# A change to a kernel

A Trainium2 kernel in raw Bass. Each change is traced through the code before it is run; then its result is given, and at the end why.

## The inputs

From the reference program:

~~~python
D_MODEL = 1024
BATCH = 1
SEQ = 256
DEPTH = 2
D_CONV = D_MODEL // 2
D_POOL = D_MODEL // 2
CONV_K = 31
POOL_WINDOWS = (2, 4, 8, 16)
N_POOL_GROUPS = len(POOL_WINDOWS)
POOL_GROUP = D_POOL // N_POOL_GROUPS
POOL_OUT_GROUP = D_MODEL // N_POOL_GROUPS
N_BRANCHES = 2
D_IN = 2 * D_CONV + D_POOL + N_BRANCHES * D_MODEL
N_EXPERT_GROUPS = 4
EXPERTS_PER_GROUP = 8
N_EXPERTS = N_EXPERT_GROUPS * EXPERTS_PER_GROUP
TOP_K = 2
D_EXPERT = D_MODEL // 4
N_MOD = 6
EPS = 1e-6
HEAD_DIM = 64
DIFF_HEADS = 4
DIFF_VDIM = 2 * HEAD_DIM
SB_HEADS = 8
DIFF_WIDTH = DIFF_HEADS * DIFF_VDIM
SB_WIDTH = SB_HEADS * HEAD_DIM
MIX_WIDTH = DIFF_WIDTH + SB_WIDTH
DIFF_QK = DIFF_HEADS * 2 * HEAD_DIM
SB_QK = SB_HEADS * HEAD_DIM
IN_WIDTH = 2 * DIFF_QK + DIFF_WIDTH + 2 * SB_QK + SB_WIDTH
Q_BLOCK = 128
PEER_HEADS = 8
N_KEYS = 128
N_EXPERTS_2 = N_KEYS * N_KEYS
PEER_TOPK = 16
HALF_Q = 128
QUERY_DIM = 2 * HALF_Q
TOKEN_CHUNK = 128
DEEPNORM_ALPHA = (2.0 * DEPTH) ** 0.25
LN_EPS = 1e-5
def setup_inputs(seed=0):
    out = dict(first_inputs(seed))
    for name, value in second_inputs(seed + 1).items():
        if name != "x":
            out[name + "_2"] = value
    return out
def setup_inputs(seed=0):
    import zlib
    import numpy as np
    out = dict(_drawn_inputs(seed))
    spreads = {}
    factors = {'conv_b': 3.312,
     'conv_ln_g': 2.701,
     'conv_ln_b': 4.582,
     'b_conv_out': 3.813,
     'b_router_group': 4.485,
     'b_router_expert': 4.693,
     'subln_g_2': 5.442}
    for name, (base, spread) in spreads.items():
        noise = np.random.default_rng([zlib.crc32(name.encode()), seed]).standard_normal(out[name].shape)
        drawn = base * np.exp(spread * noise) if base else spread * noise
        out[name] = __import__('jax').numpy.asarray(drawn.astype(out[name].dtype))
    for name, factor in factors.items():
        out[name] = (out[name] * factor).astype(out[name].dtype)
    return out
~~~

## The kernel

This version passes the check below. Parts that the changes do not touch are left out, as marked.

~~~python
import math
from contextlib import ExitStack
import concourse.bass as bass
import numpy as np
from concourse import mybir
F32 = mybir.dt.float32
BF16 = mybir.dt.bfloat16
F32R = mybir.dt.float32r
U32 = mybir.dt.uint32
I32 = mybir.dt.int32
ALU = mybir.AluOpType
ACT = mybir.ActivationFunctionType
AX = mybir.AxisListType
P = 128
D = 1024
T = 256
L = 2
KC = D // P
TH = T // P
CK = 31
DCONV = 512
CC = DCONV // P
# ... lines 23 to 25 left out
TOP = 2
EPS1, EPS2 = 1e-6, 1e-5
HD = 64
DH, SH = 4, 8
PH, PTOP, NK = 8, 16, 128
# ... lines 31 to 34 left out
SLOTS = 3
TILE = 2048
# ... lines 37 to 40 left out
J_CONV = J_POOL + POOL_T
J_OUT = J_CONV + CONV_T
# ... lines 43 to 49 stand in the diff
J_U = J_KEY + KEY_T
J_V = J_U + U_T
TILES2 = J_V + U_T
TILES = L * (TILES1 + TILES2)
LIN2_T = IN2_T + WO_T + WQ_T
# ... lines 55 to 61 stand in the diff
MOE_ORDER = []
for _p in range(MOE_PAIRS + 1):
# ... lines 64 to 66 left out
MOE_ROUNDS = len(MOE_ORDER) // MOE_SLOTS
AT_TOKEN, AT_WEIGHT, AT_EXPERT, AT_N = 0, 1, 2, 32
# ... lines 69 to 72 left out
ADA_SLOTS = 4
ADA_STEP = 2
assert ADA_GROUPS * 4 * ADA_N == 6 * D
# ... lines 76 to 81 stand in the diff
UN_WO, UN_WQ, UN_SC, UN_U = 12, 16, 24, 32
UNITS2 = UN_U + U_T
# ... lines 84 to 86 left out
def columns(parts):
    at, out = 0, {}
# ... lines 89 to 92 left out
COL1, NCOL1 = columns([("norm_g", KC), ("b_ada", 6 * KC), ("conv_w", CC * CK), ("conv_b", CC),
                       ("ln_g", CC), ("ln_b", CC), ("b_out", KC), ("pool_scale", KC), ("ffn_g", KC),
                       ("router_w", KC * NR), ("router_b", NR)])
COL2, NCOL2 = columns([("subln_g", 1), ("keep", 1), ("lambda_init", 1), ("ln1_g", KC), ("ln1_b", KC),
                       ("ln2_g", KC), ("ln2_b", KC), ("lam_q", 2 * HD), ("lam_k", 2 * HD)])
COLC, NCOLC = columns([("final_g", KC), ("c", KC)])
def program(nc, w_ada, wstream, w_moe, x_in, params1, params2, consts, inv_count, out):
    ctx = ExitStack()
    with ctx:
        def sb(name, shape, dt=F32):
            return ctx.enter_context(nc.sbuf_tensor(name, shape, dt))
        def sem(name):
            return ctx.enter_context(nc.semaphore(name))
        slot = [sb(f"slot{i}", [P, TILE]) for i in range(SLOTS)]
        w_hi = [sb(f"w_hi{i}", [P, HALF], F32R) for i in range(2)]
        w_lo = [sb(f"w_lo{i}", [P, HALF], F32R) for i in range(2)]
        arena = sb("arena", [P, NK, T])
        xT = sb("xT", [P, KC, T])
        iota = sb("iota", [P, 2 * T])
        ident = sb("ident", [P, P])
# ... lines 113 to 140 stand in the diff
        act_lo = [x_parts[:, 1, b, :] for b in range(2)]
        def par(t, cols, name):
# ... lines 143 to 146 left out
        def flat(at, n):
            return arena[:, at:at + n, :].rearrange("p a b -> p (a b)")
# ... lines 149 to 159 left out
        PPAD = [flat(77 + 5 * i, 5)[:, 0:CC * (T + 16)].rearrange("p (c t) -> p c t", c=CC) for i in range(4)]
        PLD = area(97, 4)
# ... lines 162 to 170 left out
        PICK = flat(16, 8).rearrange("p (q h s) -> p q h s", q=TOP, h=TH)
        XS = flat(24, 18).rearrange("p (k s) -> p k s", k=KC)
# ... lines 173 to 179 stand in the diff
        Y_HI, Y_LO = w_lo[0], w_lo[1]
        DQ, DK, SQT, SKT = area(0, 4), area(4, 4), area(8, 4), area(12, 4)
        DV = flat(16, 4).rearrange("p (h n) -> p h n", h=TH)
        SV = flat(20, 4).rearrange("p (h n) -> p h n", h=TH)
# ... lines 184 to 186 left out
        ATT = [area(40 + i, 1) for i in range(2)]
# ... lines 188 to 198 left out
        LN_STD, LN_SCALE, LN_SHIFT = (flat(8, 1)[:, 40 + 8 * i:42 + 8 * i] for i in range(3))
# ... lines 200 to 219 left out
        acc = ctx.enter_context(nc.psum_tensor("acc", [P, 4, 512], F32))
        duo = ctx.enter_context(nc.psum_tensor("duo", [P, 2, 512], F32))
        lin = [ctx.enter_context(nc.psum_tensor(f"lin{i}", [P, 512], F32))[:, :] for i in range(LB - 1)]
# ... lines 223 to 229 left out
        slot_free = [sem(f"slot_free{i}") for i in range(SLOTS)]
# ... lines 231 to 249 left out
        values_done = sem("values_done")
        lin_free = sem("lin_free")
        stat_in, stat_out = sem("stat_in"), sem("stat_out")
        var_ready, std_ready = sem("var_ready"), sem("std_ready")
        h_ready = sem("h_ready")
# ... lines 255 to 261 stand in the diff
        tok_turned, tok_hi, tok_lo = sem("tok_turned"), sem("tok_hi"), sem("tok_lo")
# ... lines 263 to 269 stand in the diff
        y_lo_ready, spread_done = sem("y_lo_ready"), sem("spread_done")
# ... lines 271 to 275 left out
        sc_done, smax_ready, e_ready = sem("sc_done"), sem("smax_ready"), sem("e_ready")
        att_ready, tr_done, tr_out = sem("att_ready"), sem("tr_done"), sem("tr_out")
# ... lines 278 to 281 left out
        spv_done, spv_hi, mixt_hi = sem("spv_done"), sem("spv_hi"), sem("mixt_hi")
# ... lines 283 to 290 stand in the diff
        final_ready, stored = sem("final_ready"), sem("stored")
# ... lines 292 to 300 left out
        def _(sp):
# ... lines 302 to 308 left out
            def block1_tile(l, j):
                s = j % SLOTS
                turn = l * (TILES1 // SLOTS) + j // SLOTS
                sp.wait_ge(slot_free[s], turn + 1)
                sp.dma_start(slot[s][:, :], wstream[turn * SLOTS + s]).then_inc(w_loaded[s], 16)
            def stream(first, n):
                with sp.Fori(0, n) as i:
                    for s in range(SLOTS):
                        sp.wait_ge(slot_free[s], first + i + 1)
                        sp.dma_start(slot[s][:, :], wstream[(first + i) * SLOTS + s]).then_inc(w_loaded[s], 16)
# ... lines 319 to 328 stand in the diff
                for n in range(first, first + ADA_SLOTS):
                    ada_tile(n)
                for j in range(SLOTS, TILES1):
                    block1_tile(l, j)
                    at = first + ADA_SLOTS + ADA_STEP * (j - SLOTS)
                    for n in range(at, min(at + ADA_STEP, last)):
                        ada_tile(n)
# ... lines 336 to 353 stand in the diff
            pool.dma_start(xT[:, :, :], x_in[:, :, :]).then_inc(x_loaded, 16)
            pool.dma_start(par1[:, 0:NCOL1], params1[0]).then_inc(par1_loaded, 16)
            pool.dma_start(invc[:, :, :], inv_count[:, :, :]).then_inc(inv_loaded, 16)
# ... lines 357 to 408 left out
        def _(pe):
# ... lines 410 to 419 left out
            def linear(count, j, rhs, unit, base_unit):
# ... lines 421 to 428 left out
                last.then_inc(slot_free[j % SLOTS], 1)
            for s in range(SLOTS):
                pe.sem_inc(slot_free[s], 1)
            for s in range(MOE_SLOTS):
                pe.sem_inc(moe_free[s], 1)
            pe.sem_inc(half_done, 2)
# ... lines 435 to 441 stand in the diff
            zero_row = zeros[:, 0:1].to_broadcast([P, 512])
# ... lines 443 to 445 left out
            def close_acc(done):
                for b in range(4):
                    last = mm(acc[:, b, :], zeros[:, :], zero_row, start=False, stop=True)
                last.then_inc(done, 1)
            def half_tile(rings, c, j0, pairs, outs, closed, x_low=None, x_first=False):
                pe.wait_ge(hi_ready, pairs * 2 + c + 1)
                hi, lo = w_hi[c % 2], w_lo[c % 2]
                def add(out_, w, x, start, stop):
                    a, b = (x, w) if x_first else (w, x)
                    return mm(out_, a, b, start=start, stop=stop)
                for out_, terms in outs:
                    for i, (cols_, x) in enumerate(terms):
                        add(out_, hi[:, cols_], x[0], start=(closed and i == 0), stop=False)
                if x_low is not None:
                    pe.wait_ge(*x_low)
                for out_, terms in outs:
                    for cols_, x in terms:
                        last = add(out_, hi[:, cols_], x[1], start=False, stop=False)
                last.then_inc(hi_used, 1)
                if c % 2 == 0:
                    pe.wait_ge(split_ready, pairs + c // 2 + 2)
                else:
                    j = j0 + c // 2
                    pe.wait_ge(slot_free[j % SLOTS], rings + j // SLOTS + 2)
                for out_, terms in outs:
                    for i, (cols_, x) in enumerate(terms):
                        last = add(out_, lo[:, cols_], x[0], start=False, stop=(closed and i == len(terms) - 1))
                last.then_inc(half_done, 1)
            def gather_bank(k):
                return acc[:, k % 7, :] if k % 7 < 4 else lin[k % 7 - 4]
            def whole_x(k):
                return slice(k * P, (k + 1) * P), (x_hi[:, k, :], x_lo[:, k, :])
# ... lines 478 to 650 left out
            with pe.Fori(0, L) as l:
                rings = l * (TILES2 // SLOTS) + L * (TILES1 // SLOTS)
                units = l * UNITS2 + BASE2
                stat0 = l * 4 + (L * 4 + 1)
                pairs = l * PAIRS2
                def split_linear(t):
# ... lines 657 to 677 stand in the diff
                        pe.wait_ge(smax_ready, l * 8 + d - 1)
                    for m in range(2):
                        r = slice(m * HD, (m + 1) * HD)
                        last = mm(acc[:, 2 * (d % 2) + m, 0:(b + 1) * P], DQ[r, h, b * P:(b + 1) * P],
                                  DK[r, h, 0:(b + 1) * P], start=True, stop=True)
                    last.then_inc(sc_done, 1)
                def sb_rows(hh):
                    return slice((hh % 2) * HD, (hh % 2 + 1) * HD)
                def sb_scores(hh):
                    if hh >= 2:
                        pe.wait_ge(zs_ready, l * SH + hh - 1)
                    bank, r, c = sb_bank[hh % 2], sb_rows(hh), hh // 2
                    mm(bank[:, 0:T], SKT[r, c, 0:P], SQT[r, c, :], start=True, stop=True)
                    mm(bank[:, T:SW], SKT[r, c, P:T], SQT[r, c, P:T], start=True, stop=True).then_inc(z_done, 1)
                def sb_sums(hh):
# ... lines 693 to 698 left out
                    mm(bank[:, T:SW], later[:, :], LS[:, hh, T:SW], start=True, stop=True).then_inc(sums_done, 1)
                def sb_values(w4):
                    for q in range(2):
                        pe.wait_ge(ww_ready, l * (SH // 2) + (2 * w4 + q + 1))
                        for hh in (4 * w4 + 2 * q, 4 * w4 + 2 * q + 1):
                            o, c = sb_bank[w4][sb_rows(hh), :], hh // 2 % 2
                            mm(o[:, c * T:(c + 1) * T], SV[:, 0, hh * HD:(hh + 1) * HD], WW[:, hh, 0:T],
                               start=True, stop=False)
# ... lines 707 to 729 stand in the diff
                    last = mm(o[:, P:T], DV[:, 1, h * P:(h + 1) * P], ATT_T[:, h, 1, P:T], start=False, stop=True)
# ... lines 731 to 776 left out
                pe.wait_ge(lin_free, units + UN_SC + LB)
                w = loaded(rings, J_KEY)[:, :].rearrange("p (s n) -> p s n", s=HP)
                for s in range(8):
                    th, q = divmod(s, 4)
                    pe.wait_ge(lin_free, units + UN_SC + s + 1)
                    for a in range(4):
                        hp = 4 * q + a
                        last = mm(lin[(UN_SC + s) % LB][:, a * P:(a + 1) * P], QT[:, hp, th * P:(th + 1) * P],
# ... lines 785 to 798 stand in the diff
                        a = q * TH + th
# ... lines 800 to 821 stand in the diff
                    for a in range(2):
                        outs = token_outs(lambda th: (act_hi[a][:, th * P:(th + 1) * P],
# ... lines 824 to 833 left out
        def _(act):
            A = nc.scalar.activation
            def gather_bank(k):
# ... lines 837 to 843 stand in the diff
                act.wait_ge(hi_used, number + c + 1)
                if c % 2 == 0:
                    act.wait_ge(split_ready, pairs + c // 2 + 1)
                else:
                    act.wait_ge(slot_free[(j - 1) % SLOTS], rings + (j - 1) // SLOTS + 2)
# ... lines 849 to 854 stand in the diff
                act.wait_ge(half_done, number + 2)
            def unit1(l, u):
# ... lines 857 to 867 left out
                return lin[u % LB]
            def unit2(l, u):
# ... lines 870 to 877 stand in the diff
                    tile_through(count, J_KEY)
                return lin[u % LB]
            def root(value, src, dst):
                act.wait_ge(var_ready, value)
                A(dst, src, ACT.Sqrt).then_inc(std_ready, 1)
            act.sem_inc(lin_free, LB)
# ... lines 884 to 972 left out
            with act.Fori(0, L) as l:
                units = l * UNITS2 + BASE2
                rings = l * (TILES2 // SLOTS) + L * (TILES1 // SLOTS)
# ... lines 976 to 991 stand in the diff
                    root(L * 3 + 1 + l * 2 + n + 1, LN_STD, LN_STD)
                    act.wait_ge(ln_scaled, l * 2 + n + 1)
                    A(ZN[:, 1, :], acc[:, 2:4, :].rearrange("p b n -> p (b n)"), ACT.Identity,
                      scale=LN_SCALE[:, 1:2], bias=LN_SHIFT[:, 1:2]).then_inc(far_ready, 1)
                    g, b = par(par2, COL2, name_g), par(par2, COL2, name_b)
                    for k in range(KC):
                        act.wait_ge(ln_turned, l * 8 + n * 4 + k // 2 + 1)
                        last = A(xT[:, k, :], turned_bank(k // 2)[:, k % 2 * T:(k % 2 + 1) * T], ACT.Identity,
                                 scale=g[:, k:k + 1], bias=b[:, k:k + 1])
# ... lines 1001 to 1012 left out
                def move(d):
# ... lines 1014 to 1020 stand in the diff
                    A(LS[:, hh], ZS[:, hh], ACT.Abs)
# ... lines 1022 to 1026 left out
                def sb_weights(q):
                    pair = slice(2 * q, 2 * q + 2)
# ... lines 1029 to 1038 stand in the diff
                sb_log(1)
                act.wait_ge(dpv_done, l + 1)
                for q in range(2):
                    last = A(DSQ[:, 2 * q:2 * q + 2], lin[q][:, :].rearrange("p (c t) -> p c t", c=2), ACT.Square)
# ... lines 1043 to 1046 left out
                A(DRS, accT[:, 0:4, :], ACT.Ln, scale=1.0 / (2 * HD), bias=EPS_COL).then_inc(dln_ready, 1)
                act.drain()
                A(DRS, DRS, ACT.Exp, scale=-0.5).then_inc(drs_ready, 1)
                for q in range(4):
                    sb_weights(q)
                for w4 in range(2):
# ... lines 1053 to 1061 stand in the diff
                        high_part(rings, 2 * (J_WQ + j) + 2, 0, pairs)
                        high_part(rings, 2 * (J_WQ + j) + 3, 0, pairs)
                    else:
                        high_part(rings, 0, J_U, pairs + LIN2_T)
                    A(QT[:, 2 * j:2 * j + 2], unit2(l, UN_WQ + j)[:, :].rearrange("p (c t) -> p c t", c=2),
                      ACT.Copy).then_inc(lin_free, 1)
# ... lines 1068 to 1073 left out
                def gelu(j, i):
                    halves_done(pairs * 2 + i * 6 + (2 * j + 2))
                    A(arena[:, bass.ds(i * 6 + 2 * j, 2), :],
                      lin[(UN_U + j) % LB][:, :].rearrange("p (c t) -> p c t", c=2), ACT.Gelu).then_inc(lin_free, 1)
                def u_steps(i):
                    for s in range(SLOTS):
                        high_part(rings + i, 2 * s + 1, J_U, pairs + i * 3)
                        high_part(rings + i, 2 * s + 2, J_U, pairs + i * 3)
                        gelu(s, i)
# ... lines 1083 to 1088 left out
                A(BE, BE, ACT.Exp).then_inc(be_ready, 1)
                gelu_table()
# ... lines 1091 to 1119 stand in the diff
            act.wait_ge(final_ready, 1)
# ... lines 1121 to 1123 left out
        def _(dve):
            V = nc.vector
            TT, TS, STT = V.tensor_tensor, V.tensor_scalar, V.scalar_tensor_tensor
# ... lines 1127 to 1148 left out
            def low_part(c, j, number, arena_col=None):
                dve.wait_ge(hi_ready, number + c + 1)
                if arena_col is not None:
                    TT(act_lo[c % 2].unsqueeze(1), arena[:, bass.ds(arena_col, 1), :], act_hi[c % 2].bitcast(F32).unsqueeze(1),
                       ALU.subtract).then_inc(act_lo_ready, 1)
                dve.wait_ge(half_done, number + c + 1)
                TT(w_lo[c % 2][:, :], slot[j % SLOTS][:, (c % 2) * HALF:(c % 2 + 1) * HALF], w_hi[c % 2][:, :].bitcast(F32),
                   ALU.subtract).then_inc(slot_free[j % SLOTS] if c % 2 else split_ready, 1)
# ... lines 1157 to 1472 left out
            def ln_split(done):
                for j in range(4):
                    dve.wait_ge(x_chunks, done + j + 1)
                    last = split_x(xT, slice(2 * j, 2 * j + 2))
                return last
            with dve.Fori(0, L) as l:
                units = l * UNITS2 + BASE2
                stat0 = l * 4 + (L * 4 + 1)
                root0 = l * 2 + (L * 3 + 1)
# ... lines 1482 to 1488 stand in the diff
                TT(LAM_PRODUCTS, lq, par(par2, COL2, "lam_k"), ALU.mult)
# ... lines 1490 to 1499 left out
                def shifted(d):
                    b, h = divmod(d, DH)
                    kv = (b + 1) * P
                    s = SCO[d % 2]
                    dve.wait_ge(sc_done, l * 8 + d + 1)
                    STT(s[:, :, 0:kv], acc[:, 2 * (d % 2):2 * (d % 2) + 2, 0:kv], HD ** -0.5,
                        ALIBI[:, h, b, 0:kv].unsqueeze(1).to_broadcast([P, 2, kv]), ALU.mult, ALU.add)
                    dve.drain()
                    a = 4 * (d % 2)
                    V.tensor_reduce(rsm[:, a:a + 2], s[:, :, 0:kv], AX.X, ALU.max)
                    dve.drain()
                    TS(rsm[:, a:a + 2], rsm[:, a:a + 2], -1.0, None, ALU.mult).then_inc(smax_ready, 1)
                def combined(d):
                    b, h = divmod(d, DH)
                    kv = (b + 1) * P
# ... lines 1515 to 1528 left out
                def sb_softplus(q):
                    pair = slice(2 * q, 2 * q + 2)
                    dve.wait_ge(l1_ready, l * (SH // 2) + (q + 1))
                    STT(LS[:, pair], ZS[:, pair], 0.0, LS[:, pair], ALU.max, ALU.add).then_inc(sp_ready, 1)
# ... lines 1533 to 1536 left out
                for d in range(8):
                    shifted(d)
# ... lines 1539 to 1544 stand in the diff
                sb_softplus(1)
# ... lines 1546 to 1558 left out
                TT(x_lo[:, 0:4, :], MIXT[:, 0:4], x_hi[:, 0:4, :].bitcast(F32), ALU.subtract).then_inc(mixt_split, 1)
                for w4 in range(2):
                    dve.wait_ge(spv_hi, l * 2 + w4 + 1)
                    c = slice(4 + 2 * w4, 6 + 2 * w4)
# ... lines 1563 to 1569 stand in the diff
                for c in range(2 * J_WQ + 2, 2 * LIN2_T):
                    low_part(c, c // 2, number)
                number = l * (2 * PAIRS2) + 2 * LIN2_T
# ... lines 1573 to 1649 left out
                for th in range(TH):
                    TT(picks[:, 2, th, :].rearrange("p (h j) -> p h j", h=PH), BE[:, th],
# ... lines 1652 to 1685 stand in the diff
                for c in range(U_T // SLOTS * 6, 2 * U_T):
# ... lines 1687 to 1691 left out
def kernel(**inputs):
# ... lines 1693 to 1705 left out
    at = 0
    def put(t):
        nonlocal at
        stream[at:at + t.shape[0], :, 0:t.shape[2]] = t
        at += t.shape[0]
    def halved(t):
        return t.reshape(-1, P, KC, 2, P).transpose(0, 1, 3, 2, 4).reshape(-1, P, TILE)
    for l in range(L):
        put(k_tiles(f["w_in"][l], [0, 2, 1, 3] + list(range(4, 14))))
        put(f["pool_w"][l].transpose(1, 0, 2).reshape(1, P, -1))
        put(f["w_conv_out"][l].reshape(CC, P, 2, 512).transpose(2, 1, 0, 3).reshape(2, P, -1))
# ... lines 1717 to 1723 stand in the diff
        u = f["expert_u_2"][l].reshape(P, U_T, 2, KC, P)
# ... lines 1725 to 1728 left out
    par1 = np.stack([np.concatenate([
# ... lines 1730 to 1764 left out
~~~

## The check

Each version is built for the chip and then run in the instruction-level simulator with its race detector on. The run must end, and the outputs must be finite and agree with the reference within bounds. A version can fail by a data race, a semaphore race, a deadlock, NaN or inf, wrong values, a read of memory that it has not written, or a refusal by the build. The simulator fills memory that was never written with NaN and refuses most reads of bytes that still belong to an earlier tile.

## Change 1, to the kernel above

~~~diff
--- before.py
+++ after.py
@@ -43,7 +43,8 @@
 TILES1 = J_OUT + OUT_T
 MEAN_AT, VAR_AT = 10, 12
 IN2_T, WO_T, WQ_T, KEY_T, U_T = 12, 4, 8, 1, NK // 2
-VALUE_TILES = (4, 5, 10, 11)
+QK_T = 8
+VALUE_TILES = range(QK_T, IN2_T)
 J_WO = IN2_T
 J_WQ = J_WO + WO_T
 J_KEY = J_WQ + WQ_T
@@ -55,7 +56,9 @@
 PAIRS2 = LIN2_T + 2 * U_T
 CAP = 64
 WINDOWS = 2 * T + CAP
-MOE_SLOTS = 9
+MOE_SLOTS = 13
+MOE_HOME, MOE_RING, MOE_X = 9, 2, 2
+assert MOE_HOME + MOE_RING + MOE_X == MOE_SLOTS
 OVER = 7
 STEPS = NE + OVER
 MOE_PAIRS = (STEPS + 1) // 2
@@ -76,6 +79,17 @@
 assert TILES1 % SLOTS == 0 and TILES2 % SLOTS == 0
 HEAD = 13
 G4 = T // 4
+HOTS = 2
+C_TAIL = 2 * SLOTS * HEAD
+C_GATES = C_TAIL + 3
+GROUPS_AT = {}
+for _g in range(G4):
+    GROUPS_AT.setdefault(C_GATES + _g // 4 * 3 + (0, 1, 2, 2)[_g % 4], []).append(_g)
+assert max(GROUPS_AT) == 2 * U_T
+def tokens_gated(tile):
+    return 4 * sum(len(gs) for c, gs in GROUPS_AT.items() if c <= 2 * tile + 2)
+def columns_filled(c):
+    return (c - 3) // 2 * 2 + 2
 LB = 3
 UN_POOL, UN_CONV, UN_OUT, UN_ROUT = 14, 18, 22, 26
 UNITS1 = 27
@@ -113,28 +127,28 @@
         ones = sb("ones", [P, P])
         later = sb("later", [P, P])
         zeros = sb("zeros", [P, P], BF16)
-        par1 = sb("par", [P, max(NCOL1, NCOL2)])
+        par1 = sb("par", [P, max(NCOL1, NCOL2 + T)])
         par2 = par1
         cst = sb("cst", [P, NCOLC])
         c_act = sb("c_act", [P, KC])
-        c_wide = sb("c_wide", [P, KC, 32])
         mods = sb("mods", [P, L * 6 * KC])
         mod = sb("mod", [P, 6 * KC])
         gain = sb("gain", [P, 2 * KC])
-        picksT = sb("picksT", [P, 3, T])
-        invc = sb("invc", [P, CC, T])
-        attr = sb("attr", [P, TH, TOP, AT_N])
+        slotsT = iota[:, P:3 * P].bitcast(BF16).rearrange("p (q t) -> p q t", q=2)
+        gatesT = par1[:, NCOL2:NCOL2 + T]
         expect = sb("expect", [P, MOE_PAIRS])
         table = sb("table", [P, STEPS + 1 + OVER + 1], I32)
         slot_w = sb("slot_w", [P, 2])
         lamb = sb("lamb", [P, 16])
         rsm = sb("rsm", [P, 16])
         REGION = nc.sbuf_usable_end // 32 * 32 - 4 * 2 * KC * T
-        assert nc.sbuf_base <= REGION
         x_parts = nc.alloc_sbuf_tensor_at("x_parts", [P, 2, KC, T], F32R, offset=REGION)
-        HOTS = 3
-        hot = nc.alloc_sbuf_tensor_at("hot", [P, HOTS, 2, 4, P], F32, offset=REGION)
-        gated_hot = nc.alloc_sbuf_tensor_at("gated_hot", [P, 2, 4, P], F32, offset=REGION + 4 * HOTS * 8 * P)
+        SHARED = REGION - 4 * HOTS * 8 * P
+        assert nc.sbuf_base <= SHARED
+        hot = nc.alloc_sbuf_tensor_at("hot", [P, HOTS, 2, 4, P], F32, offset=SHARED)
+        invc = nc.alloc_sbuf_tensor_at("invc", [P, CC, T], F32, offset=SHARED)
+        c_wide = nc.alloc_sbuf_tensor_at("c_wide", [P, KC, 32], F32, offset=SHARED + 4 * CC * T)
+        attr = nc.alloc_sbuf_tensor_at("attr", [P, TH, TOP, AT_N], F32, offset=SHARED + 4 * (CC * T + KC * 32))
         ada_home = nc.alloc_sbuf_tensor_at("ada_home", [P, 2, TILE], F32, offset=REGION)
         x_hi, x_lo = x_parts[:, 0], x_parts[:, 1]
         act_hi = [x_parts[:, 0, b, :] for b in range(2)]
@@ -173,7 +187,8 @@
         XW = [flat(42 + 4 * b, 4).rearrange("p (k s) -> p k s", k=KC) for b in range(2)]
         XA = flat(50, 3)[0:AT_N, 0:WINDOWS]
         RT2 = flat(53, 3)
-        moe_slot = [flat(56 + 8 * i, 8) for i in range(MOE_SLOTS)]
+        moe_slot = [flat(56 + 8 * i, 8) for i in range(MOE_HOME)] + [slot[i][:, :] for i in range(MOE_RING)]
+        moe_slot += [ada_home[:, i, :] for i in range(MOE_X)]
         XTOK = [x_parts[:, q].rearrange("p k t -> p (k t)") for q in range(2)]
         PICKS = w_hi[0][:, :].rearrange("p (h s) -> p h s", h=TH)
         SPREAD = [w_hi[1][:, b * T:(b + 1) * T] for b in range(2)]
@@ -255,7 +270,7 @@
         pooled_ready, mixed_ready = sem("pooled_ready"), sem("mixed_ready")
         cvn_ready, cvs_ready = sem("cvn_ready"), sem("cvs_ready")
         h2_ready = sem("h2_ready")
-        h2_split, mixt_split, x3_split = sem("h2_split"), sem("mixt_split"), sem("x3_split")
+        mixt_split, x3_split = sem("mixt_split"), sem("x3_split")
         rl_ready, re_ready = sem("rl_ready"), sem("re_ready")
         moe_loaded = [sem(f"moe_loaded{i}") for i in range(MOE_SLOTS)]
         moe_free = [sem(f"moe_free{i}") for i in range(MOE_SLOTS)]
@@ -263,7 +278,7 @@
         onehot_ready, counted = sem("onehot_ready"), sem("counted")
         picks_ready, attr_done, attr_out = sem("picks_ready"), sem("attr_done"), sem("attr_out")
         gathered, gather_out = sem("gathered"), sem("gather_out")
-        table_made, over_ready, ring_open = sem("table_made"), sem("over_ready"), sem("ring_open")
+        table_made, over_ready = sem("table_made"), sem("over_ready")
         window_ready, gu_done, silu_done = sem("window_ready"), sem("gu_done"), sem("silu_done")
         act_ready, turned, act_t_ready = sem("act_ready"), sem("turned"), sem("act_t_ready")
         spread_ready, y_done, y_hi_ready = sem("spread_ready"), sem("y_done"), sem("y_hi_ready")
@@ -283,8 +298,9 @@
         bl_ready, be_ready = sem("bl_ready"), sem("be_ready")
         routed = sem("routed")
         ptr_done, ptr_out = sem("ptr_done"), sem("ptr_out")
-        hot_ready, scaled_hot = sem("hot_ready"), sem("scaled_hot")
+        hot_ready, scaled_hot, applied = sem("hot_ready"), sem("scaled_hot"), sem("applied")
         g_done, gated = sem("g_done"), sem("gated")
+        gelu_ready = sem("gelu_ready")
         acc_done, ln_scaled = sem("acc_done"), sem("ln_scaled")
         near_ready, far_ready = sem("near_ready"), sem("far_ready")
         ln_turned, x_chunks = sem("ln_turned"), sem("x_chunks")
@@ -319,10 +335,16 @@
             def expert_tile(l, i, at):
                 s = i % MOE_SLOTS
                 sp.wait_ge(moe_free[s], l * MOE_ROUNDS + i // MOE_SLOTS + 1)
+                if i < MOE_SLOTS and s >= MOE_HOME + MOE_RING:
+                    sp.wait_ge(gather_out, l * KC + KC)
+                elif i < MOE_SLOTS and s >= MOE_HOME:
+                    sp.wait_ge(slot_free[s - MOE_HOME], (l + 1) * (TILES1 // SLOTS) + 1)
                 sp.dma_start(moe_slot[s], w_moe[at]).then_inc(moe_loaded[s], 16)
             for l in range(L):
                 first, last = ada_range(l)
                 for j in range(SLOTS):
+                    if l >= 1 and j < MOE_RING:
+                        sp.wait_ge(moe_free[MOE_HOME + j], l * MOE_ROUNDS + 1)
                     block1_tile(l, j)
                 if l >= 1:
                     sp.wait_ge(moe_out, l)
@@ -336,18 +358,18 @@
                 for s in range(ADA_SLOTS):
                     sp.wait_ge(ada_free[s], last // ADA_SLOTS + 1)
                 sp.wait_ge(mixed_ready, l + 1)
-                sp.sem_inc(ring_open, 1)
                 first_over = MOE_AT[NE, 0]
                 for i, (step, q) in enumerate(MOE_ORDER):
                     if i == first_over:
                         sp.wait_ge(over_ready, l + 1)
-                        sp.sem_inc(ring_open, 1)
                     if step < NE:
                         expert_tile(l, i, l * (3 * NE) + (3 * step + q))
                     else:
                         j = STEPS + 1 + step - NE
                         e = sp.value_load(table[0:1, j:j + 1], min_val=0, max_val=NE - 1)
                         expert_tile(l, i, (l * NE + e) * 3 + q)
+            for s in range(MOE_RING):
+                sp.wait_ge(moe_free[MOE_HOME + s], L * MOE_ROUNDS + 1)
             stream(L * (TILES1 // SLOTS), L * (TILES2 // SLOTS))
         @block.gpsimd
         def _(pool):
@@ -435,7 +457,6 @@
             pe.sem_inc(hi_used, 2)
             for s in range(ADA_SLOTS):
                 pe.sem_inc(ada_free[s], 1)
-            pe.sem_inc(g_done, 2)
             pe.wait_ge(consts_made, 1)
             pe.wait_ge(zeros_made, 1)
             pe.wait_ge(wide_ready, 1)
@@ -657,21 +678,24 @@
                     for n in range(2):
                         half_tile(rings, 2 * t + n, 0, pairs,
                                   [(lin[t % LB][:, n * T:(n + 1) * T], [whole_x(k) for k in range(KC)])], True)
-                def split_values(t):
-                    bank = lin[t % LB]
-                    mm(bank[:, :], zeros[:, :], zero_row, start=True, stop=False)
-                    for a in range(2):
-                        outs = [(bank[:, th * T:(th + 1) * T],
-                                 [(slice(k * T, (k + 1) * T),
-                                   [x_parts[:, q, 4 * a + k, th * P:(th + 1) * P] for q in range(2)])
-                                  for k in range(KC // 2)]) for th in range(TH)]
-                        half_tile(rings, 2 * t + a, 0, pairs, outs, False, x_first=True)
-                    mm(bank[:, :], zeros[:, :], zero_row, start=False, stop=True).then_inc(values_done, 1)
+                def value_half(v, a):
+                    bank = lin[1]
+                    if a == 0:
+                        if v >= 1:
+                            pe.wait_ge(lin_free, units + (QK_T + v + LB))
+                        mm(bank[:, :], zeros[:, :], zero_row, start=True, stop=False)
+                    outs = [(bank[:, th * T:(th + 1) * T],
+                             [(slice(k * T, (k + 1) * T),
+                               [x_parts[:, q, 4 * a + k, th * P:(th + 1) * P] for q in range(2)])
+                              for k in range(KC // 2)]) for th in range(TH)]
+                    half_tile(rings, 2 * (QK_T + v) + a, 0, pairs, outs, False, x_first=True)
+                    if a == 1:
+                        mm(bank[:, :], zeros[:, :], zero_row, start=False, stop=True).then_inc(values_done, 1)
                 pe.wait_ge(alpha_made, 1)
                 pe.wait_ge(x2_ready, l + 1)
-                for j in range(IN2_T):
+                for j in range(QK_T):
                     pe.wait_ge(lin_free, units + j + 1)
-                    (split_values if j in VALUE_TILES else split_linear)(j)
+                    split_linear(j)
                 def scores(d):
                     b, h = divmod(d, DH)
                     if d >= 2:
@@ -707,23 +731,28 @@
                             last = mm(o[:, c * T + P:(c + 1) * T], SV[:, 1, hh * HD:(hh + 1) * HD],
                                       WW[:, hh, T:SW], start=False, stop=True)
                     last.then_inc(spv_done, 1)
-                pe.wait_ge(lin_free, units + IN2_T + LB)
+                pe.wait_ge(lin_free, units + QK_T + LB)
                 for d in range(2):
                     scores(d)
                     sb_scores(d)
+                def att_turn(d):
+                    pe.wait_ge(att_ready, l * 8 + d + 1)
+                    if d >= 1:
+                        pe.wait_ge(tr_out, l * 8 + d)
+                    for kb in range(d // DH + 1):
+                        last = nc.tensor.transpose(lin[0][:, kb * P:(kb + 1) * P],
+                                                   ATT[d % 2][:, 0, kb * P:(kb + 1) * P], ident[:, :])
+                    last.then_inc(tr_done, 1)
                 for d in range(8):
-                    b, h = divmod(d, DH)
                     if d + 2 < 8:
                         scores(d + 2)
                         sb_scores(d + 2)
-                    pe.wait_ge(att_ready, l * 8 + d + 1)
-                    if d >= 2:
-                        pe.wait_ge(tr_out, l * 8 + d - 1)
-                    for kb in range(b + 1):
-                        last = nc.tensor.transpose(lin[d % 2][:, kb * P:(kb + 1) * P],
-                                                   ATT[d % 2][:, 0, kb * P:(kb + 1) * P], ident[:, :])
-                    last.then_inc(tr_done, 1)
+                    value_half(d // 2, d % 2)
+                    if d >= 1:
+                        att_turn(d - 1)
+                att_turn(7)
                 pe.wait_ge(tr_out, l * 8 + 8)
+                pe.wait_ge(lin_free, units + IN2_T + LB)
                 for h in range(DH):
                     o = lin[h // 2][:, h % 2 * T:(h % 2 + 1) * T]
                     mm(o, DV[:, 0, h * P:(h + 1) * P], ATT_T[:, h, 0, :], start=True, stop=False)
@@ -785,14 +814,14 @@
                                   w[:, hp, :], start=True, stop=True)
                     last.then_inc(slot_free[J_KEY % SLOTS] if s == 7 else part_done, 1)
                 pairs_u = pairs + LIN2_T
-                def u_tile(j, i):
-                    pe.wait_ge(lin_free, units + i * SLOTS + (UN_U + j + 1))
-                    for a in range(2):
-                        half_tile(rings + i, 2 * j + a, J_U, pairs_u + i * SLOTS,
-                                  [(lin[(UN_U + j) % LB][:, a * T:(a + 1) * T], [whole_x(k) for k in range(KC)])], True)
+                def u_half(c, i):
+                    out_ = lin[(UN_U + c // 2) % LB][:, c % 2 * T:(c % 2 + 1) * T]
+                    half_tile(rings + i, c, J_U, pairs_u + i * SLOTS, [(out_, [whole_x(k) for k in range(KC)])], True)
                 with pe.Fori(0, HEAD) as i:
                     for s in range(SLOTS):
-                        u_tile(s, i)
+                        pe.wait_ge(lin_free, units + i * SLOTS + (UN_U + s + 1))
+                        u_half(2 * s, i)
+                        u_half(2 * s + 1, i)
                 pe.wait_ge(routed, l + 1)
                 for q in range(3):
                     for th in range(TH):
@@ -800,22 +829,20 @@
                         last = nc.tensor.transpose(acc[:, 2 + a // 4, (a % 4) * P:(a % 4 + 1) * P],
                                                    picks[:, q, th, :], ident[:, :])
                 last.then_inc(ptr_done, 1)
-                with pe.Fori(HEAD, U_T // SLOTS) as i:
-                    for s in range(SLOTS):
-                        u_tile(s, i)
-                u_tile(U_T - 1, 0)
-                def gate_group(g, i):
-                    n = l * G4 + i * 6 + g
-                    pe.wait_ge(scaled_hot, n + 1)
+                def gate_group(g):
+                    pe.wait_ge(scaled_hot, l * G4 + (g + 1))
+                    if g >= 4:
+                        pe.wait_ge(applied, l * G4 + (g - 3))
                     for t in range(4):
-                        last = mm(acc[:, g % HOTS, t * P:(t + 1) * P], gated_hot[:, g % 2, t, :],
+                        last = mm(acc[:, g % 4, t * P:(t + 1) * P], hot[:, g % HOTS, 0, t, :],
                                   hot[:, g % HOTS, 1, t, :], start=True, stop=True)
                     last.then_inc(g_done, 1)
-                with pe.Fori(0, G4 // 6) as i:
-                    for g in range(6):
-                        gate_group(g, i)
-                for g in range(G4 // 6 * 6, G4):
-                    gate_group(g, 0)
+                for c in range(C_TAIL, 2 * U_T):
+                    if c % 2 == 0:
+                        pe.wait_ge(lin_free, units + (UN_U + c // 2 + 1))
+                    u_half(c % 6, c // 6)
+                    for g in GROUPS_AT.get(c + 1, []):
+                        gate_group(g)
                 pe.wait_ge(gated, l + 1)
                 residual()
                 def v_tile(j, i):
@@ -837,7 +864,7 @@
                 return acc[:, k % 7, :] if k % 7 < 4 else lin[k % 7 - 4]
             def tile_through(rings, j):
                 act.wait_ge(slot_free[j % SLOTS], rings + j // SLOTS + 2)
-            def high_part(rings, c, j0, pairs, arena_col=None):
+            def high_part(rings, c, j0, pairs, arena_col=None, final=None):
                 j = j0 + c // 2
                 number = pairs * 2
                 act.wait_ge(w_loaded[j % SLOTS], (rings + j // SLOTS + 1) * 16)
@@ -849,6 +876,8 @@
                 last = A(w_hi[c % 2][:, :], slot[j % SLOTS][:, (c % 2) * HALF:(c % 2 + 1) * HALF], ACT.Copy)
                 if arena_col is not None:
                     act.wait_ge(half_done, number + c + 1)
+                    if final is not None:
+                        act.wait_ge(gated, final)
                     last = A(act_hi[c % 2].unsqueeze(1), arena[:, bass.ds(arena_col, 1), :], ACT.Copy)
                 last.then_inc(hi_ready, 1)
             def halves_done(number):
@@ -870,8 +899,6 @@
                 count = l * (TILES2 // SLOTS) + L * (TILES1 // SLOTS)
                 if UN_SC <= u < UN_SC + 7:
                     act.wait_ge(part_done, l * PARTS2 + (L * PARTS1 + u - UN_SC + 1))
-                elif u in VALUE_TILES:
-                    act.wait_ge(values_done, l * len(VALUE_TILES) + VALUE_TILES.index(u) + 1)
                 elif u < UN_SC:
                     halves_done(l * (2 * PAIRS2) + (2 * u + 2))
                 else:
@@ -976,16 +1003,17 @@
                 pairs = l * PAIRS2
                 high_part(rings, 0, 0, pairs)
                 high_part(rings, 1, 0, pairs)
-                for j in range(IN2_T):
+                for j in range(QK_T):
                     high_part(rings, 2 * j + 2, 0, pairs)
                     high_part(rings, 2 * j + 3, 0, pairs)
-                    bank = unit2(l, j)[:, :].rearrange("p (c t) -> p c t", c=2)
                     which, half = divmod(j, 2)
-                    if which in (2, 5):
-                        dst = (DV if which == 2 else SV)[:, :, half * T:(half + 1) * T]
-                    else:
-                        dst = {0: DQ, 1: DK, 3: SQT, 4: SKT}[which][:, 2 * half:2 * half + 2]
-                    A(dst, bank, ACT.Copy).then_inc(lin_free, 1)
+                    A((DQ, DK, SQT, SKT)[which][:, 2 * half:2 * half + 2],
+                      unit2(l, j)[:, :].rearrange("p (c t) -> p c t", c=2), ACT.Copy).then_inc(lin_free, 1)
+                def values_out(v):
+                    act.wait_ge(values_done, l * len(VALUE_TILES) + (v + 1))
+                    which, half = divmod(v, 2)
+                    A((DV, SV)[which][:, :, half * T:(half + 1) * T],
+                      lin[1][:, :].rearrange("p (c t) -> p c t", c=2), ACT.Copy).then_inc(lin_free, 1)
                 act.wait_ge(lam_in, l + 1)
                 A(lamb[:, 2:4], lamb[:, 0:2], ACT.Exp).then_inc(lam_exp, 1)
                 def ln_normalized(n, name_g, name_b):
@@ -1014,7 +1042,7 @@
                     b, h = divmod(d, DH)
                     act.wait_ge(tr_done, l * 8 + d + 1)
                     A(ATT_T[:, h, 0:b + 1, b * P:(b + 1) * P],
-                      lin[d % 2][:, 0:(b + 1) * P].rearrange("p (k q) -> p k q", k=b + 1),
+                      lin[0][:, 0:(b + 1) * P].rearrange("p (k q) -> p k q", k=b + 1),
                       ACT.Copy).then_inc(tr_out, 1)
                 def sb_decay(hh):
                     act.wait_ge(zs_ready, l * SH + hh + 1)
@@ -1029,10 +1057,16 @@
                     act.wait_ge(wl_ready, l * SH + (2 * q + 2))
                     A(WW[:, pair], WW[:, pair], ACT.Exp).then_inc(ww_ready, 1)
                 for d in range(8):
+                    if d >= 2 and d % 2 == 0:
+                        values_out(d // 2 - 1)
                     soft(d)
                     sb_decay(d)
                     if d >= 1:
-                        move(d - 1)
+                        high_part(rings, 2 * QK_T + d + 1, 0, pairs)
+                    if d >= 2:
+                        move(d - 2)
+                values_out(3)
+                move(6)
                 act.drain()
                 sb_log(0)
                 move(7)
@@ -1053,9 +1087,8 @@
                     act.wait_ge(spv_done, l * 2 + w4 + 1)
                     A(x_hi[:, 4 + 2 * w4:6 + 2 * w4], sb_bank[w4][:, :].rearrange("p (c t) -> p c t", c=2),
                       ACT.Copy).then_inc(spv_hi, 1)
-                for j in range(WO_T):
-                    high_part(rings, 2 * (J_WO + j) + 2, 0, pairs)
-                    high_part(rings, 2 * (J_WO + j) + 3, 0, pairs)
+                for c in range(2 * J_WO + 1, 2 * J_WQ + 2):
+                    high_part(rings, c, 0, pairs)
                 ln_normalized(0, "ln1_g", "ln1_b")
                 for j in range(WQ_T):
                     if j < WQ_T - 1:
@@ -1091,29 +1124,34 @@
                 with act.Fori(HEAD - 1, HEAD) as i:
                     u_steps(i)
                 act.wait_ge(ptr_done, l + 1)
-                A(picksT[:, 0:2, :], acc[:, 2, :].rearrange("p (q t) -> p q t", q=2), ACT.Copy)
-                A(picksT[:, 2, :], acc[:, 3, 0:T], ACT.Copy).then_inc(ptr_out, 1)
-                with act.Fori(HEAD, U_T // SLOTS) as i:
-                    u_steps(i)
-                high_part(rings, 2 * U_T - 1, J_U, pairs)
-                gelu(U_T - 1, 0)
-                def scale_group(g, i):
-                    n = l * G4 + i * 6 + g
-                    act.wait_ge(hot_ready, n + 1)
-                    act.wait_ge(g_done, n + 1)
+                A(slotsT, acc[:, 2, :].rearrange("p (q t) -> p q t", q=2), ACT.Copy)
+                A(gatesT, acc[:, 3, 0:T], ACT.Copy).then_inc(ptr_out, 1)
+                def gelu_parts(t):
+                    done = tokens_gated(t)
+                    bank = lin[(UN_U + t) % LB][:, :].rearrange("p (c t) -> p c t", c=2)
+                    halves_done(pairs * 2 + 2 * t + 2)
+                    if done > 0:
+                        last = A(bank[:, :, 0:done], bank[:, :, 0:done], ACT.Gelu)
+                    if done < T:
+                        last = A(arena[:, 2 * t:2 * t + 2, done:T], bank[:, :, done:T], ACT.Gelu)
+                    last.then_inc(gelu_ready, 1)
+                def scale_group(g):
+                    act.wait_ge(hot_ready, l * G4 + (g + 1))
                     for t in range(4):
-                        last = A(gated_hot[:, g % 2, t, :], hot[:, g % HOTS, 0, t, :], ACT.Identity,
-                                 scale=picksT[:, 2, bass.ds(i * 24 + (4 * g + t), 1)])
+                        last = A(hot[:, g % HOTS, 0, t, :], hot[:, g % HOTS, 0, t, :], ACT.Identity,
+                                 scale=gatesT[:, 4 * g + t:4 * g + t + 1])
                     last.then_inc(scaled_hot, 1)
-                with act.Fori(0, G4 // 6) as i:
-                    for g in range(6):
-                        scale_group(g, i)
-                for g in range(G4 // 6 * 6, G4):
-                    scale_group(g, 0)
-                act.wait_ge(gated, l + 1)
+                for c in range(C_TAIL, 2 * U_T):
+                    if c + 1 < 2 * U_T:
+                        high_part(rings, c + 1, J_U, pairs)
+                    if c % 2 == 0 and c > C_TAIL:
+                        gelu_parts(c // 2 - 1)
+                    for g in GROUPS_AT.get(c + 1, []):
+                        scale_group(g)
+                gelu_parts(U_T - 1)
                 with act.Fori(0, U_T // SLOTS) as i:
                     for c in range(2 * SLOTS):
-                        high_part(rings + i, c, J_V, pairs + i * 3 + U_T, i * 6 + c)
+                        high_part(rings + i, c, J_V, pairs + i * 3 + U_T, i * 6 + c, l + 1 if c == 0 else None)
                 for c in range(U_T // SLOTS * 6, 2 * U_T):
                     high_part(rings, c, J_V, pairs + U_T, c)
                 ln_normalized(1, "ln2_g", "ln2_b")
@@ -1482,7 +1520,7 @@
                 def moved2(u):
                     dve.wait_ge(lin_free, units + u + 1 + LB)
                 number = l * (2 * PAIRS2)
-                for c in range(2 * IN2_T + 2):
+                for c in range(2 * QK_T + 1):
                     low_part(c, c // 2, number)
                 dve.wait_ge(par2_loaded, l * 16 + 16)
                 lq = par(par2, COL2, "lam_q")
@@ -1539,6 +1577,7 @@
                     sb_scaled(d)
                     if d >= 1:
                         combined(d - 1)
+                    low_part(2 * QK_T + 1 + d, QK_T + (d + 1) // 2, number)
                 combined(7)
                 dve.drain()
                 sb_softplus(0)
@@ -1563,7 +1602,7 @@
                     last = TT(x_lo[:, c, :], sb_bank[w4][:, :].rearrange("p (c t) -> p c t", c=2),
                               x_hi[:, c, :].bitcast(F32), ALU.subtract)
                 last.then_inc(mixt_split, 1)
-                for c in range(2 * J_WO + 2, 2 * J_WQ + 2):
+                for c in range(2 * J_WO + 1, 2 * J_WQ + 2):
                     low_part(c, c // 2, number)
                 ln_statistics(l * 2 + 1, root0 + 1)
                 ln_split(l * 8).then_inc(x3_split, 1)
@@ -1652,34 +1691,43 @@
                        BS[:, th].unsqueeze(2).to_broadcast([P, PH, PTOP]), ALU.mult)
                 dve.drain().then_inc(routed, 1)
                 low_part(HEAD_C, J_U + HEAD_C // 2, number)
-                with dve.Fori(HEAD, U_T // SLOTS) as i:
-                    for c in range(2 * SLOTS):
-                        low_part(c, J_U + c // 2, number + i * 6)
-                for c in range(U_T // SLOTS * 6, 2 * U_T):
-                    low_part(c, J_U + c // 2, number)
-                def hot_rows(g, i):
-                    at = bass.ds(i * 24 + 4 * g, 4)
+                def hot_rows(g):
                     TT(hot[:, g % HOTS], iota[:, 0:P].unsqueeze(1).unsqueeze(1).to_broadcast([P, 2, 4, P]),
-                       picksT[:, 0:2, at].unsqueeze(3).to_broadcast([P, 2, 4, P]), ALU.is_equal)\
+                       slotsT[:, :, 4 * g:4 * g + 4].unsqueeze(3).to_broadcast([P, 2, 4, P]), ALU.is_equal)\
                         .then_inc(hot_ready, 1)
-                def apply_gates(g, i):
-                    dve.wait_ge(g_done, l * G4 + i * 6 + g + 3)
-                    a = arena[:, :, bass.ds(i * 24 + 4 * g, 4)]
-                    TT(a, a, acc[:, g % HOTS, :].rearrange("p (t n) -> p n t", t=4), ALU.mult)
-                dve.wait_ge(ptr_out, l + 1)
-                dve.wait_ge(lin_free, units + UNITS2 + LB)
-                V.memset(lamb[:, 8:9], 0.0)
-                for g in range(HOTS):
-                    hot_rows(g, 0)
-                with dve.Fori(0, G4 // 6) as i:
-                    for g in range(6):
-                        apply_gates(g, i)
-                        hot_rows(g + HOTS, i)
-                for g in range(G4 // 6 * 6, G4):
-                    apply_gates(g, 0)
-                    if g + HOTS < G4:
-                        hot_rows(g + HOTS, 0)
-                dve.drain().then_inc(gated, 1)
+                def apply_gates(g, filled):
+                    dve.wait_ge(g_done, l * G4 + (g + 1))
+                    a = arena[:, :, 4 * g:4 * g + 4]
+                    gate = acc[:, g % 4, :].rearrange("p (t n) -> p n t", t=4)
+                    last = TT(a[:, 0:filled], a[:, 0:filled], gate[:, 0:filled], ALU.mult)
+                    if filled < NK:
+                        last = V.tensor_copy(a[:, filled:NK], gate[:, filled:NK])
+                    last.then_inc(applied, 1)
+                def gated_columns(t):
+                    dve.drain()
+                    dve.wait_ge(gelu_ready, l * (U_T - C_TAIL // 2) + (t - C_TAIL // 2 + 1))
+                    done = tokens_gated(t)
+                    if done > 0:
+                        a = arena[:, 2 * t:2 * t + 2, 0:done]
+                        bank = lin[(UN_U + t) % LB][:, :].rearrange("p (c t) -> p c t", c=2)
+                        TT(a, a, bank[:, :, 0:done], ALU.mult).then_inc(lin_free, 1)
+                    else:
+                        dve.sem_inc(lin_free, 1)
+                for c in range(C_TAIL, 2 * U_T + 2):
+                    if c < 2 * U_T:
+                        low_part(c, J_U + c // 2, number)
+                    if c == C_TAIL:
+                        dve.wait_ge(ptr_out, l + 1)
+                        for g in range(HOTS):
+                            hot_rows(g)
+                    if c % 2 == 1 and c >= C_TAIL + 3:
+                        gated_columns((c - 3) // 2)
+                    for g in GROUPS_AT.get(c, []):
+                        apply_gates(g, columns_filled(c))
+                        if g + HOTS < G4:
+                            hot_rows(g + HOTS)
+                    if c == 2 * U_T:
+                        dve.drain().then_inc(gated, 1)
                 with dve.Fori(0, U_T // SLOTS) as i:
                     for c in range(2 * SLOTS):
                         low_part(c, J_V + c // 2, number + i * 6 + 2 * U_T, i * 6 + c)
@@ -1717,7 +1765,7 @@
         put(k_tiles(f["w_out"][l]))
     for l in range(L):
         t = k_tiles(f["w_in_2"][l])
-        put(np.stack([t[j] if j in VALUE_TILES else halved(t[j])[0] for j in range(IN2_T)]))
+        put(np.stack([halved(t[j])[0] for j in (0, 1, 2, 3, 6, 7, 8, 9)] + [t[j] for j in (4, 5, 10, 11)]))
         put(f["w_o_2"][l].reshape(WO_T, 2, P, D).transpose(0, 2, 1, 3).reshape(WO_T, P, -1))
         put(halved(k_tiles(f["w_query_2"][l])))
         put(f["sub_keys_2"][l].transpose(3, 0, 1, 2).reshape(1, P, -1))
~~~

### Trace

1. Hunks in order.
- Constants: `QK_T = 8`, `MOE_SLOTS` 9 to 13, `HOTS = 2`, `C_TAIL = 78`, `C_GATES = 81`, `GROUPS_AT`.
- Memory: `slotsT` is a bf16 view of `iota`; `gatesT` lies in `par1`; `hot`, `invc`, `c_wide`, `attr` share `SHARED`; `gated_hot` goes.
- `moe_slot` gains `slot[0:2]` and `ada_home`.
- Semaphores: `h2_split`, `ring_open` go; `applied`, `gelu_ready` come.
- SP: new waits around expert tiles and the ring.
- PE: the `g_done` preset goes; `value_half` uses `lin[1]`, `att_turn` uses `lin[0]`; gate groups join the U tail on `acc[:, g % 4]`.
- ACT: `values_out`, `move`, `gelu_parts`, `scale_group` in place, `final`.
- DVE: `low_part` ranges, `apply_gates`, `gated_columns`.
- Host: tile order.

2. Constants. Group g sits at c = 81 + 3(g//4) + (0,1,2,2): g0 81, g1 82, g2 and g3 83, g4 84, g63 128 = 2·U_T, so the assert holds. `MOE_ORDER` and `MOE_AT` are left out; steps run to `STEPS` = 39, and 39·3 = 117 divides by both 9 and 13. Other uses of `h2_split` and `ring_open` are not printed; the diff removes both increments of `ring_open` and no wait.

3. Memory. `iota[:, 128:384]` is 512 bf16, giving [P,2,256]; slot numbers below 128 are exact. `hot` takes 8192 bytes; `invc` 4096, `c_wide` 1024 and `attr` 512 end at 5632. These serve block 1, and `hot` is first written in block 2 after `ptr_out`. The SBUF total cannot be formed. ACT's write of `gatesT` in layer 1 follows `halves_done` waits well past layer 0's `scale_group` reads.

4. Expert slots. Slots 9 and 10 wait for `slot_free` at (l+1)·TILES1/3 + 1, the last ring use of the layer. The ring reloads only after `moe_free` reaches l·MOE_ROUNDS + 1. Slots 11 and 12 overlay `x_parts` and wait for `gather_out` at l·8+8. `Y_HI`, `Y_LO` live in `w_lo`. Other `x_parts` users inside the expert phase are left out.

5. Attention interleave, layer 0. `value_half(d//2, d%2)` is half c = 16+d and needs `hi_ready` 17+d. ACT makes c = 16, 17 in trip j=7 and c = 17+d at d≥1, then 25 onward. DVE makes low parts 0..16, then 17+d, then 25 onward: no gap. ACT's `high_part(17+d)` needs `hi_used` from half 15+d, which PE ran at trip d−1. PE's `att_turn(d-1)` needs `tr_out` d−1, from `move(d-2)` on ACT trip d, which needs `tr_done` d−1 from PE trip d−1. No cycle. `lin[1]`: v=1 waits `lin_free` units+12, given only by `values_out(0)`. `ATT[d % 2]` reuse by `combined(d+1)`: it precedes `low_part(19+d)` but follows `low_part(18+d)`, whose high part follows `move(d-2)` only; the body of `combined` is left out.

6. Tail liveness. PE at c: `u_half(c)`, then groups of c+1. ACT at c: `high_part(c+1)`, `scale_group` of c+1. DVE at c: `low_part(c)`, apply, `hot_rows(g+2)`. `scale_group(2)` on ACT trip 82 needs `hot_ready` 3, given on DVE trip 81 after `g_done` 1 from PE trip 80. `scale_group(3)` needs DVE trip 82: `low_part(82)` needs `high_part(82)` (ACT trip 81) and `g_done` 2 (PE trip 81). `scale_group(4)` on ACT trip 83 needs DVE trip 83, which needs `high_part(83)` and `g_done` 3 from PE trip 82, both earlier. PE's g=4 waits `applied` 1. No cycle. PE transposes into `acc` banks 2, 3 are read by ACT before `ptr_out`, and gate matmuls follow through `hot_ready`.

7. Arena bookkeeping. `gated_columns(t)` runs at c = 2t+3 before the applies of that c, so groups with c ≤ 2t+2 are applied: this matches `tokens_gated`. Tile 39: done = 0, ACT writes columns 78:80; apply at c=81 has filled = 80, after the `gelu_ready` wait. At c=82 filled = 80; tile 40 has done = 8, its columns 80:82 hold copied gates for tokens 0:8. At c=128 filled = 126 and tile 63 has done = 256. ACT writes tokens done:T of columns 2t:2t+2; DVE applies of later groups run at c ≥ 2t+3, after the wait. Values agree.

8. `lin_free` in the tail. PE tile t waits units+UN_U+t+1, met once tile t−3 is released. Tiles 36, 37, 38 are released by ACT's `gelu`, tile 39 onward by DVE. Can different increments mix? `gated_columns(39)` waits `gelu_ready` 1, which is ACT's `gelu_parts(39)`, issued after `halves_done` and later than `gelu(38)`; `ptr_out` was also waited. The mix closes.

9. The moved `gated` increment. The DVE loop runs c to 129. `dve.drain().then_inc(gated, 1)` fires at c = 128. At c = 129 comes `gated_columns(63)`, with done = 256: `TT(a, a, bank[:, :, 0:done], ...)` writes `arena[:, 126:128, :]` and reads `lin[(32+63) % 3]` = `lin[2]`. So `gated` no longer covers it. Who reads those columns? ACT's `high_part(rings, c, J_V, ..., c)` for c = 126, 127, and, behind its `hi_ready`, DVE's `low_part` of the same halves. The ACT call waits `half_done` number+c+1, so V half 124 finished on PE, which needed `low_part(124)` on DVE, issued after `gated_columns(63)` and after many later DVE operations carrying increments. The DVE queue is strict FIFO, as the Trainium skill, PSUM — Partial Sum Buffer, states, so the read is ordered. V tiles write `acc`, not `lin`, through `token_outs`, which is left out. `acc` reads by `apply_gates(63)` precede the drain.

10. Same-engine neighbours. The Trainium skill, VectorE: DVE Perf Modes, warns that a same-engine read after write needs a wait. `gated_columns` drains first. `apply_gates(g)` writes tokens 4g:4g+4, disjoint from its neighbours. `hot_rows(g+2)` overwrites `hot[g % 2]` after `g_done` g+1, which follows ACT's scaling through `scaled_hot`. `apply_gates` reads head columns after `ptr_out`, which ACT issues after `gelu`. In `gelu_parts` two ACT operations touch disjoint tokens and the last carries `gelu_ready`. ACT writes PSUM in fp32, which is legal; PE writes that bank only after `lin_free`. DVE reads one PSUM input each.

11. Slot counters after the loop change. `u_half(c % 6, c // 6)` for c = 126 gives i = 21, j = J_U, ring +21, equal to ACT's `high_part(rings, 126, J_U, pairs)`. DVE's `low_part(HEAD_C, ...)` before the loop remains; `HEAD_C` is left out. The old loop also began at half 78 after it, so the range is unchanged.

12. Next layer. `value_half` with v=0 and `att_turn(0)` follow `lin_free` units+11, all eight QK tiles moved. The DV matmuls into `lin[0]`, `lin[1]` follow `tr_out` 8 and `lin_free` units+15, all four `values_out`. The final `lin_free` count stays 12+…+64 per layer.

13. Weighing. No printed line gives a certain fault. The riskiest new accesses are the late `gated_columns(63)`, closed by the `half_done` wait in `high_part`, and the expert loads into `ada_home`, closed by `sp.wait_ge(gather_out, l * KC + KC)`. The residual risk is a data race in unprinted code (`ATT` reuse, `x_parts` in the expert phase) or a leftover semaphore name. The forecast is a pass.

Verdict before the run: it passes the check (chance of passing: 57 in 100).

### Result

The version passed the check. It also gave the right result on a Trainium2 chip.

## Why change 1 passed

A near version failed with a data race:

~~~text
PsumBankConflict: PSUM bank conflict (core 0): DVE READ(acc) and the earlier PE WRITE(acc) both use PSUM bank 0, partitions 0-31, and nothing orders them: the earlier instruction is PE instruction #3220 and engine DVE is only synchronized with PE instructions through #3217.
Prior Instruction I-5676 :  PE Matmult out=[dt.float32@acc_set+256:[[2048, 128], [1, 128]]] in=[dt.float32@arena_set+1280:[[32768, 64], [1, 128]], dt.float32@arena_set+256:[[32768, 64], [1, 128]]] start_tensor_calc=True stop_tensor_calc=True tile_size=(64, 128) tile_position=(0, 0) 
[cut]
~~~

From that version to this one (the hunks that bear on the fault; 2 others are left out):

~~~diff
--- before.py
+++ after.py
@@ -680,9 +680,9 @@
                                   [(lin[t % LB][:, n * T:(n + 1) * T], [whole_x(k) for k in range(KC)])], True)
                 def value_half(v, a):
-                    bank = acc[:, 2 + v % 2, :]
+                    bank = lin[1]
                     if a == 0:
-                        if v >= 2:
-                            pe.wait_ge(lin_free, units + (QK_T + v - 1 + LB))
-                        mm(bank, zeros[:, :], zero_row, start=True, stop=False)
+                        if v >= 1:
+                            pe.wait_ge(lin_free, units + (QK_T + v + LB))
+                        mm(bank[:, :], zeros[:, :], zero_row, start=True, stop=False)
                     outs = [(bank[:, th * T:(th + 1) * T],
                              [(slice(k * T, (k + 1) * T),
@@ -691,5 +691,5 @@
                     half_tile(rings, 2 * (QK_T + v) + a, 0, pairs, outs, False, x_first=True)
                     if a == 1:
-                        mm(bank, zeros[:, :], zero_row, start=False, stop=True).then_inc(values_done, 1)
+                        mm(bank[:, :], zeros[:, :], zero_row, start=False, stop=True).then_inc(values_done, 1)
                 pe.wait_ge(alpha_made, 1)
                 pe.wait_ge(x2_ready, l + 1)
@@ -703,5 +703,5 @@
                     for m in range(2):
                         r = slice(m * HD, (m + 1) * HD)
-                        last = mm(acc[:, m, d % 2 * T:d % 2 * T + (b + 1) * P], DQ[r, h, b * P:(b + 1) * P],
+                        last = mm(acc[:, 2 * (d % 2) + m, 0:(b + 1) * P], DQ[r, h, b * P:(b + 1) * P],
                                   DK[r, h, 0:(b + 1) * P], start=True, stop=True)
                     last.then_inc(sc_done, 1)
@@ -736,17 +736,20 @@
                     scores(d)
                     sb_scores(d)
+                def att_turn(d):
+                    pe.wait_ge(att_ready, l * 8 + d + 1)
+                    if d >= 1:
+                        pe.wait_ge(tr_out, l * 8 + d)
+                    for kb in range(d // DH + 1):
+                        last = nc.tensor.transpose(lin[0][:, kb * P:(kb + 1) * P],
+                                                   ATT[d % 2][:, 0, kb * P:(kb + 1) * P], ident[:, :])
+                    last.then_inc(tr_done, 1)
                 for d in range(8):
-                    b, h = divmod(d, DH)
                     if d + 2 < 8:
                         scores(d + 2)
                         sb_scores(d + 2)
                     value_half(d // 2, d % 2)
-                    pe.wait_ge(att_ready, l * 8 + d + 1)
-                    if d >= 2:
-                        pe.wait_ge(tr_out, l * 8 + d - 1)
-                    for kb in range(b + 1):
-                        last = nc.tensor.transpose(lin[d % 2][:, kb * P:(kb + 1) * P],
-                                                   ATT[d % 2][:, 0, kb * P:(kb + 1) * P], ident[:, :])
-                    last.then_inc(tr_done, 1)
+                    if d >= 1:
+                        att_turn(d - 1)
+                att_turn(7)
                 pe.wait_ge(tr_out, l * 8 + 8)
                 pe.wait_ge(lin_free, units + IN2_T + LB)
@@ -1011,5 +1014,5 @@
                     which, half = divmod(v, 2)
                     A((DV, SV)[which][:, :, half * T:(half + 1) * T],
-                      acc[:, 2 + v % 2, :].rearrange("p (c t) -> p c t", c=2), ACT.Copy).then_inc(lin_free, 1)
+                      lin[1][:, :].rearrange("p (c t) -> p c t", c=2), ACT.Copy).then_inc(lin_free, 1)
                 act.wait_ge(lam_in, l + 1)
                 A(lamb[:, 2:4], lamb[:, 0:2], ACT.Exp).then_inc(lam_exp, 1)
@@ -1055,14 +1058,16 @@
                     A(WW[:, pair], WW[:, pair], ACT.Exp).then_inc(ww_ready, 1)
                 for d in range(8):
+                    if d >= 2 and d % 2 == 0:
+                        values_out(d // 2 - 1)
                     soft(d)
                     sb_decay(d)
                     if d >= 1:
-                        move(d - 1)
                         high_part(rings, 2 * QK_T + d + 1, 0, pairs)
-                    if d >= 2 and d % 2 == 0:
-                        values_out(d // 2 - 1)
+                    if d >= 2:
+                        move(d - 2)
+                values_out(3)
+                move(6)
                 act.drain()
                 sb_log(0)
-                values_out(3)
                 move(7)
                 sb_log(1)
~~~

The tightest place is the PSUM layout of the attention phase, where the value tiles now need a bank while the scores are in flight. The near version put values in `acc[:, 2 + v % 2, :]` and packed both score parities into banks 0 and 1 at column `d % 2 * T`. `scores(0)` and `scores(1)` are issued with no wait between them, since the `smax_ready` wait applies only for d ≥ 2, while `shifted(0)` waits only for `sc_done` at l·8+1. DVE could therefore read bank 0 at column 0 while PE wrote column 256. The message shows a matmul to `acc_set+256` with 64-row operands at `arena_set+256` and `arena_set+1280`, which are head 1 of `DQ` and `DK`, so it is `scores(1)` with m = 0. The DVE line is cut, but PE #3217, the last one DVE had waited for, is three before #3220: it fits the last matmul of `scores(0)`, with the two of `sb_scores(0)` between, and so the read is the `STT` of `shifted(0)`. The rule is in the message and in the Trainium skill, PSUM — Partial Sum Buffer: two engines on one bank and quadrant collide even at different addresses. They agree.

The passing version keeps `acc[:, 2 * (d % 2) + m, 0:(b + 1) * P]`, so even d uses banks 0, 1 and odd d uses 2, 3. `scores(d)` reuses a pair only after `smax_ready` l·8+d−1, given by `shifted(d-2)`. Values move to `lin[1]`, guarded by `lin_free` at units+QK_T+v+LB (units+12 for v = 1). Transposes use `lin[0]`, guarded by `tr_out` at l·8+d.

The trace in hindsight. Step 5 came nearest: it closed `lin[1]` with `lin_free` units+12, but never checked the score banks in `acc`, where the near version broke. Its count "c = 17+d at d≥1, then 25 onward" holds: recounted, halves 16, 17, then 18 to 24, then 25. Step 5 is false in its `ATT` sentence: `att_turn(d)` reads `ATT[d % 2]`, and there are two buffers, so the next use of that buffer is by `combined(d+2)`, on DVE trip d+3 after `low_part(19+d)`, and not by `combined(d+1)`. Step 2 guessed `NE` = 32 and three tiles per step. Steps 4, 5 (`combined`), 9 (`token_outs`) and 11 (`HEAD_C`) rested on left-out lines. The pass settles the `ATT` reuse, `x_parts` in the expert phase, the leftover semaphore names and the SBUF space.

To carry over. When a change makes room in PSUM for a new accumulation beside double-buffered matmul outputs, check that the buffer one engine reads and the buffer TensorE writes next lie in different banks, or that a wait orders them. Different columns of one bank do not separate them.
